# A change to a kernel

A Trainium2 kernel in raw Bass. Each change is traced through the code before it is run; then its result is given, and at the end why.

## The inputs

From the reference program:

~~~python
D_MODEL = 1024
BATCH = 1
SEQ = 1024
DEPTH = 2
DEC_BATCH = 8
DEC_SEQ = 1
PAST_LEN = 256
PAGE_SIZE = 128
N_LAYERS_A = DEPTH // 2
N_LAYERS_B = DEPTH - N_LAYERS_A
HEADS_A = 8
DK_A = 128
DV_A = 128
KEY_W_A = HEADS_A * DK_A
VAL_W_A = HEADS_A * DV_A
QKV_W_A = 2 * KEY_W_A + VAL_W_A
PROJ_W_A = QKV_W_A + VAL_W_A + 2 * HEADS_A
CONV_W = 4
GDN_CHUNK = 64
BRANCH_WINDOWS = (128, 512, 2048)
BRANCH_DILATIONS = (1, 4, 16)
N_BRANCH = 3
HEADS_B = 8
KV_HEADS_B = 2
GQA_B = HEADS_B // KV_HEADS_B
HEAD_DIM_B = 64
Q_W_B = N_BRANCH * HEADS_B * HEAD_DIM_B
KV_W_B = N_BRANCH * 2 * KV_HEADS_B * HEAD_DIM_B
OUT_W_B = HEADS_B * HEAD_DIM_B
Q_BLOCK = 128
D_FF = 4 * D_MODEL
EPS = 1e-6
kernel_name = 'yoco_gdn_dilated_alibi_decoder_step'
_drawn_inputs = setup_inputs
def setup_inputs(seed: int = 0) -> dict:
    key = jax.random.key(seed)
    ks = jax.random.split(key, 24)
    f32 = jnp.float32
    nrm = lambda k, shape, s: jax.random.normal(k, shape, f32) * s
    gain = lambda k, shape: 1.0 + 0.02 * jax.random.normal(k, shape, f32)
    dt = jnp.exp(jax.random.uniform(ks[5], (N_LAYERS_A, HEADS_A), f32, np.log(1e-3), np.log(1e-1)))
    return {
        'x_prompt': nrm(ks[0], (BATCH, SEQ, D_MODEL), 1.0),
        'x_sample': nrm(ks[1], (DEC_BATCH, DEC_SEQ, D_MODEL), 1.0),
        'state_a_rec': nrm(ks[2], (N_LAYERS_A, DEC_BATCH, HEADS_A, DK_A, DV_A), 0.1),
        'state_a_conv': nrm(ks[3], (N_LAYERS_A, DEC_BATCH, CONV_W - 1, QKV_W_A), 1.0),
        'cache_b0_kv': nrm(ks[4], (DEC_BATCH, min(BRANCH_WINDOWS[0], PAST_LEN), 2, KV_HEADS_B, HEAD_DIM_B), 1.0),
        'cache_b1_kv': nrm(ks[6], (DEC_BATCH, min(BRANCH_WINDOWS[1], PAST_LEN), 2, KV_HEADS_B, HEAD_DIM_B), 1.0),
        'cache_b2_kv': nrm(ks[7], (DEC_BATCH, min(BRANCH_WINDOWS[2], PAST_LEN), 2, KV_HEADS_B, HEAD_DIM_B), 1.0),
        'norm_mix': gain(ks[8], (DEPTH, D_MODEL)),
        'norm_mlp': gain(ks[9], (DEPTH, D_MODEL)),
        'w_in_a': nrm(ks[10], (N_LAYERS_A, D_MODEL, PROJ_W_A), D_MODEL ** -0.5),
        'conv_a': nrm(ks[11], (N_LAYERS_A, CONV_W, QKV_W_A), CONV_W ** -0.5),
        'a_log': jnp.log(jax.random.uniform(ks[12], (N_LAYERS_A, HEADS_A), f32, 1.0, 16.0)),
        'dt_bias': dt + jnp.log(-jnp.expm1(-dt)),
        'norm_o_a': gain(ks[13], (N_LAYERS_A, DV_A)),
        'w_out_a': nrm(ks[14], (N_LAYERS_A, VAL_W_A, D_MODEL), VAL_W_A ** -0.5),
        'norm_kv': gain(ks[15], (D_MODEL,)),
        'w_kv': nrm(ks[16], (D_MODEL, KV_W_B), D_MODEL ** -0.5),
        'w_q_b': nrm(ks[17], (N_LAYERS_B, D_MODEL, Q_W_B), D_MODEL ** -0.5),
        'w_o_b': nrm(ks[18], (N_LAYERS_B, OUT_W_B, D_MODEL), OUT_W_B ** -0.5),
        'w_up': nrm(ks[19], (DEPTH, D_MODEL, D_FF), D_MODEL ** -0.5),
        'w_down': nrm(ks[20], (DEPTH, D_FF, D_MODEL), D_FF ** -0.5),
        'norm_final': gain(ks[21], (D_MODEL,)),
    }
def setup_inputs(seed=0):
    import zlib
    import numpy as np
    out = dict(_drawn_inputs(seed))
    spreads = {}
    factors = {'norm_o_a': 4.694, 'norm_kv': 22.384, 'norm_final': 20.314, 'norm_mlp': 3.748}
    for name, (base, spread) in spreads.items():
        noise = np.random.default_rng([zlib.crc32(name.encode()), seed]).standard_normal(out[name].shape)
        drawn = base * np.exp(spread * noise) if base else spread * noise
        out[name] = __import__('jax').numpy.asarray(drawn.astype(out[name].dtype))
    for name, factor in factors.items():
        out[name] = (out[name] * factor).astype(out[name].dtype)
    return out
~~~

## The kernel

This version passes the check below. Parts that the changes do not touch are left out, as marked.

~~~python
from collections import namedtuple
from contextlib import ExitStack, contextmanager
import numpy as np
import concourse.bass as bass
from concourse import mybir
F32 = mybir.dt.float32
F32R = mybir.dt.float32r
BF16 = mybir.dt.bfloat16
ALU = mybir.AluOpType
ACT = mybir.ActivationFunctionType
AXX = mybir.AxisListType.X
P = 128
D_MODEL = 1024
SEQ = 1024
# ... lines 15 to 18 left out
KT = D_MODEL // P
CH = SEQ // P
HALF = 512
NT = SEQ + NS
CUTS = (0, 352, 704, NT)
THIRDS = [slice(CUTS[n], CUTS[n + 1]) for n in range(3)]
HD = 64
# ... lines 26 to 32 left out
NEG = -1.0e30
TAKES = (0, 1, 2, 5, 6, 7)
UW = 4
# ... lines 36 to 66 left out
def tile_of(i):
    b, tile = 2 - i // 8, i % 8
    return b, tile, i % 2, 1 if b == 2 or (b == 1 and tile % 2 == 0) or tile == 0 else 2
# ... lines 70 to 78 left out
    def __init__(self, eng, sem, room=()):
        self.eng, self.sem = eng, sem
# ... lines 81 to 84 left out
    def value(self, name):
        n = self.n.get(name, self.first(name))
        assert n > 0, name
        return n if self.turn is None else n + self.turn * self.per.get(name, 0)
    def skip(self, name, n=1):
        self.n[name] = self.n.get(name, self.first(name)) + n
    def next(self, name, n=1):
        self.skip(name, n)
        return self.value(name)
    def add(self, name, n=1):
        self.skip(name, n)
        self.last = name
        return n
# ... lines 98 to 113 left out
def build(nc, t):
    ctx = ExitStack()
    made = {}
    def sem(name):
        if name not in made:
            made[name] = ctx.enter_context(nc.semaphore(name))
        return made[name]
    offset = [1152]
    def at(name, shape, dt, where=None, word=4):
        size = int(np.prod(shape[1:])) * word
        if where is None:
            place = offset[0]
            offset[0] += -(-size // 32) * 32
        else:
            place = where[0]
            where[0] += -(-size // 32) * 32
            assert where[0] <= where[1], (name, where)
        return nc.alloc_sbuf_tensor_at(name, list(shape), dt, offset=place)
# ... lines 132 to 147 left out
    region = offset[0]
    END = 229368
# ... lines 150 to 205 left out
    assert a[0] <= region + 4 * 3 * (NT + 4)
    slot_2 = 1152 + 2 * UW * HALF * 4
    first_sq = [at(f"first_sq{n}", [P, UW, SEQ], F32, [slot_2 + n * RING * UW * HALF * 4, END]) for n in range(2)]
    s_state = [at(f"s_state{n}", [P, HEADS // 2, NS, P], F32, [slot_2 + n * RING * UW * HALF * 4, END]) for n in range(2)]
    half = UW * NT * 4
    o_in = at("o_in", [P, UW, NT], F32, [x_start + KT * NT * 4, region])
    x_half = [at(f"x_half{n}", [P, UW, NT], F32, [x_start + n * KT * NT * 4 + half, region]) for n in range(2)]
    a = area()
    a[0] += KT * NT * 4
    u_hi = at("u_hi", [P, UW, NT], F32R, a)
    u_lo = at("u_lo", [P, UW, NT], F32R, a)
    relu = at("relu", [P, 352], F32, a)
    a = [region + 2 * KT * NT * 4 + 1408, END]
# ... lines 219 to 224 left out
    prob_t = at("prob_t", [P, 2, 8, P], F32, a)
    bias = at("bias", [P, 8, 2 * P], F32, a)
    o_out = at("o_out", [P, 2, OW], F32, a)
# ... lines 228 to 234 stand in the diff
    s_q = at("s_q", [P, 4 * BRANCH, NS], F32, a)
    dist = at("dist", [P, 3, P], F32, a)
    slopes = at("slopes", [P, BRANCH, 8], F32, a)
    stats = at("stats", [P, 3, 2, 8], F32, a)
    merge_stats = at("merge_stats", [P, 2, 2, 2, 8], F32, a)
    share = at("share", [P, 4, BRANCH, 8], F32, a)
    total = at("total", [P, 5, 8], F32, a)
    prob = at("prob", [P, 2, 8, 2 * P], F32, [(END - 4 * 2 * 8 * 2 * P) // 32 * 32, END])
    assert a[0] <= (END - 4 * 2 * 8 * 2 * P) // 32 * 32
    q_wide = at("q_wide", [P, 4, SEQ], F32, [(END - 4 * 2 * 8 * 2 * P) // 32 * 32, END])
    a = [region + KT * NT * 4 + 4 * 2 * SEQ, END]
    merge = at("merge", [P, 2, 2, 8 * HD], F32, a)
    a = [region + KT * NT * 4 + 4 * (2 * 2 * SEQ + SEQ), END]
    merged = at("merged", [P, 2, 8 * HD], F32, a)
    out_t = [v_feat[:, n, 0:4 * P] for n in (1, 0)]
    part = at("part", [P, 2, 8 * HD], F32, area(region + 4 * CH * P))
    a = [x_start, region]
    x_b = at("x_b", [P, KT, NT], F32, a)
    u_hi_b = at("u_hi_b", [P, UW, NT], F32R, a)
    u_lo_b = at("u_lo_b", [P, UW, NT], F32R, a)
    a = area()
    x_hi_b = at("x_hi_b", [P, KT, NT], F32R, a)
    x_lo_b = at("x_lo_b", [P, KT, NT], F32R, a)
    layers = (Layer(x, x_hi, x_lo, u_hi, u_lo), Layer(x_b, x_hi_b, x_lo_b, u_hi_b, u_lo_b))
    a = [x_start, x_start + KT * NT * 4]
# ... lines 260 to 268 left out
    psum = ctx.enter_context(nc.psum_tensor("psum", [P, 8, HALF], F32))
# ... lines 270 to 272 left out
    halves = [slice(0, HALF), slice(HALF, SEQ)]
# ... lines 274 to 288 left out
    def hc(h):
        return slice(4 * h, 4 * h + 4)
# ... lines 291 to 316 left out
    def _(sp):
        L = Lane(sp, sem, room=["raw_free", "q_tile_free", "merge_free"])
# ... lines 319 to 344 left out
            sp.wait_ge(sem("x_ready"), L.next("x_ready", KT))
            sp.dma_start(t["x_mid"][:, :, THIRDS[third]], x[:, :, THIRDS[third]]
            ).then_inc(sem("x_saved"), L.add("x_saved", 16))
# ... lines 348 to 354 stand in the diff
            third, tile = divmod(n, 4)
            d = DIL[b]
            sp.wait_ge(sem("product_free"), L.next("product_free"))
# ... lines 358 to 360 left out
        def load_query(i):
            b, tile, par, _ = tile_of(i)
# ... lines 363 to 366 left out
            sp.dma_start(q_tile[:, par], t["q"][:, 4 * b:4 * b + 4, tile * P:(tile + 1) * P]
            ).then_inc(sem(f"part{par}_landed"), L.add(f"part{par}_landed", 16))
        def load_merge(c):
            rows = slice(c * P, (c + 1) * P)
            sp.wait_ge(sem("merge_free"), L.next("merge_free"))
            sp.dma_start(merge[:, c % 2], t["att"][rows, :, 0:8 * HD]
            ).then_inc(sem(f"merge{c % 2}_landed"), L.add(f"merge{c % 2}_landed", 16))
            sp.dma_start(merge_stats[:, c % 2].rearrange("p b m s -> p b (m s)"), t["att"][rows, :, 8 * HD:]
            ).then_inc(sem(f"merge{c % 2}_landed"), L.add(f"merge{c % 2}_landed", 16))
        def attention_traffic():
            for part in range(2):
                weight(U_KVQ + 2, part)
            L.skip("x_ready", 4 * KT)
            for third in range(3):
# ... lines 381 to 387 stand in the diff
            for b in (2, 1):
                store_keys(b)
            for part in range(2):
# ... lines 391 to 400 left out
            for step in range(STEPS):
                for unit, part in LOADS.get(step, ()):
                    weight(U_KVQ + unit, part)
                for place in range(3 * step, 3 * step + 3):
                    for n in range(dense_done(place - 2) // KT, dense_done(place - 1) // KT):
                        g, tiles, _, m = dense_product(n)
# ... lines 407 to 445 left out
        for part in range(2):
# ... lines 447 to 466 left out
        for part in range(2):
# ... lines 468 to 483 left out
    def _(act):
        L = Lane(act, sem, room=["square_free"])
        lay = layers[0]
        def split_hi(unit, slot, parts=(0, 1)):
            for part in parts:
                act.wait_ge(sem(f"raw{part}_landed"), L.next(f"raw{part}_landed", 16))
                for k in range(2):
                    done = act.activation(w_hi[:, slot, 2 * part + k], w_raw[:, part, k], ACT.Copy,
                                          scale=gains[:, unit * UW + 2 * part + k:unit * UW + 2 * part + k + 1])
                done.then_inc(sem("weight_half_hi"), L.add("weight_half_hi"))
        def skip(*banks):
            for b in banks:
                L.skip(f"bank{b}_full"), L.skip(f"bank{b}_free")
# ... lines 497 to 504 left out
        def norm_root(third):
# ... lines 506 to 508 left out
            ).then_inc(sem("bank3_free"), L.add("bank3_free"))
# ... lines 510 to 550 left out
        for third, b in enumerate((6, 7, 5)):
            act.wait_ge(sem(f"bank{b}_full"), L.next(f"bank{b}_full"))
            act.activation(ab_feat[:, THIRDS[third]], psum[0:4 * HEADS, b, 0:width(third)], ACT.Copy
            ).then_inc(sem(f"bank{b}_free"), L.add(f"bank{b}_free"))
# ... lines 555 to 560 left out
        act.sem_inc(sem("bank4_free"), L.add("bank4_free"))
# ... lines 562 to 566 left out
        act.activation(dtb[:, 0], dtb[:, 0], ACT.Exp).then_inc(sem("act_order"), L.add("act_order"))
# ... lines 568 to 574 left out
        act.activation(e_pos, g_sum, ACT.Exp).then_inc(sem("act_order"), L.add("act_order"))
        act.activation(e_last, e_last, ACT.Exp).then_inc(sem("act_order"), L.add("act_order"))
# ... lines 577 to 580 left out
        def tap0(head, n, cols):
            act.activation(conv_out(head, n)[:, cols], pre[:, n, cols], ACT.Copy,
                           scale=cw[:, head * 12 + n * 4:head * 12 + n * 4 + 1]
# ... lines 584 to 597 left out
        def front(head):
            last = head == HEADS - 1
            blk = blk_of(head)
            def keys(h):
                for c in range(4 * h, 4 * h + 4):
                    done = act.activation(k_tok[:, c], psum[:, 3 + h, (c % 4) * P:(c % 4 + 1) * P], ACT.Copy,
                                          scale=gt[:, 4, head * CH + c:head * CH + c + 1])
# ... lines 605 to 637 left out
            for h, b in enumerate((4, 6)):
                act.wait_ge(sem(f"bank{b}_full"), L.next(f"bank{b}_full"))
                act.activation(v_conv[:, halves[h]], psum[:, b], ACT.Square
                ).then_inc(sem(f"bank{b}_free"), L.add(f"bank{b}_free"))
            act.wait_ge(sem("bank6_free"), L.value("bank6_free"))
            act.sem_inc(sem("q_squares_ready"), L.add("q_squares_ready"))
            act.wait_ge(sem("product_free"), L.next("product_free", 3))
        def samples_norms():
            act.wait_ge(sem("s_sums_full"), L.next("s_sums_full"))
            act.activation(s_u[:, 0:2], psum[:, 2, 0:2 * HEADS * NS].rearrange("p (k n) -> p k n", k=2), ACT.Sqrt,
                           bias=eps[:, 0:1]).then_inc(sem("s_norms_ready"), L.add("s_norms_ready"))
# ... lines 649 to 651 left out
        def levels(head):
            last = head == HEADS - 1
            for level in range(1, LEVELS + 1):
# ... lines 655 to 670 left out
                if level == 5:
                    act.activation(s_z[:, head], z_g[:, SEQ:NT], ACT.Copy).then_inc(sem("act_order"), L.add("act_order"))
# ... lines 673 to 689 left out
        def recurrence(head):
# ... lines 691 to 720 left out
            act.wait_ge(sem("bank3_free"), L.value("bank3_free"))
# ... lines 722 to 788 left out
        def attention_layer():
# ... lines 790 to 798 left out
            def keep_values(b, h, bank):
                act.wait_ge(sem(f"bank{bank}_full"), L.next(f"bank{bank}_full"))
                act.activation(v_keys[:, b % 2, hc(h)], psum[:, bank].rearrange("p (c n) -> p c n", n=P), ACT.Copy
                ).then_inc(sem(f"bank{bank}_free"), L.add(f"bank{bank}_free"))
# ... lines 803 to 807 left out
            def turned(cur, hs):
                if cur[3] == 2:
                    act.wait_ge(sem("bank5_full"), L.next("bank5_full"))
                    act.activation(prob_t[:, 0, hc(hs)], psum[:, 5].rearrange("p (c n) -> p c n", n=P), ACT.Copy
                    ).then_inc(sem("bank5_free"), L.add("bank5_free"))
            def exps(step, nxt, hs):
# ... lines 814 to 823 stand in the diff
                b, tile, par, _ = cur
                act.wait_ge(sem("out_taken"), L.next("out_taken"))
                if b == 0:
                    return
                for g in range(2):
                    rows = slice(g * HD, (g + 1) * HD)
                    if b == 1:
                        dst = t["att"][:, 0].rearrange("(n r) w -> n r w", r=4)[
                            par * P + g * HD:par * P + (g + 1) * HD, tile // 2:tile // 2 + 1]
                    else:
                        dst = t["att"][:, 1].rearrange("(n r) w -> n r w", r=16)[:, 2 * tile + g:2 * tile + g + 1]
                    act.dma_start(dst, o_out[rows, par].unsqueeze(1)
                    ).then_inc(sem(f"out{par}_stored"), L.add(f"out{par}_stored", 16))
# ... lines 837 to 845 left out
            for step in range(STEPS):
                prev = tile_of(step - 2) if step > 1 else None
                cur = tile_of(step - 1) if 0 < step < 25 else None
                nxt = tile_of(step) if step < 24 else None
# ... lines 850 to 873 left out
                if 17 <= step < 25:
                    act.wait_ge(sem("share_args_ready"), L.next("share_args_ready"))
                    act.activation(share[:, 1], share[:, 0], ACT.Exp).then_inc(sem("shares_ready"), L.add("shares_ready"))
# ... lines 877 to 896 left out
    def _(pool):
        L = Lane(pool, sem)
# ... lines 899 to 914 left out
        for c in range(CH):
            par = c % 2
            big, sums = merge_stats[:, par, :, 0], merge_stats[:, par, :, 1]
            own = stats[:, (16 + c) % 3]
            pool.wait_ge(sem(f"merge{par}_landed"), L.next(f"merge{par}_landed", 32))
# ... lines 920 to 926 left out
            pool.sem_inc(sem("share_args_ready"), L.add("share_args_ready"))
# ... lines 928 to 944 left out
    def _(dve):
        L = Lane(dve, sem, room=["out0_stored", "out1_stored", "head_output_stored", "state_stored"])
        v = dve
        lay = layers[0]
        for name, n in CREDIT.items():
            v.sem_inc(sem(name), n)
# ... lines 951 to 958 left out
        def skip(*banks):
            for b in banks:
                L.skip(f"bank{b}_full"), L.skip(f"bank{b}_free")
        def x_square(third, k):
            total = sq_sums[:, third % 2, 0:width(third)]
            one, two = (sq_part[:, n, 0:width(third)] for n in range(2))
            v.wait_ge(sem("square_ready"), L.next("square_ready"))
            if k == 1:
                v.tensor_tensor(total, one, two, ALU.add).then_inc(sem("square_free"), L.add("square_free", 2))
# ... lines 968 to 977 left out
        def norm_diagonal(third):
            rows = width(third) // 4
            v.wait_ge(sem("bank3_free"), L.next("bank3_free"))
            L.skip("bank3_full")
            v.reciprocal(rs_col[0:rows, third, 1], rs_col[0:rows, third, 0]).then_inc(sem("dve_order"), L.add("dve_order"))
# ... lines 983 to 986 left out
        def norm_scales(third):
            v.wait_ge(sem("bank4_full"), L.next("bank4_full"))
            v.tensor_copy(rs[:, THIRDS[third]], psum[:, 4, 0:width(third)]
            ).then_inc(sem("bank4_free"), L.add("bank4_free"))
# ... lines 991 to 1026 left out
        v.tensor_tensor(w_ab[:], w_ab[:], b3(g_ab[:], KT, 2 * HEADS), ALU.mult).then_inc(sem("dve_order"), L.add("dve_order"))
        v.wait_ge(sem(L.last), L.value(L.last))
        v.tensor_copy(w_ab_split[:, :, 0], w_ab[:]).then_inc(sem("dve_order"), L.add("dve_order"))
# ... lines 1030 to 1046 left out
        ).then_inc(sem("dve_order"), L.add("dve_order"))
# ... lines 1048 to 1050 left out
        for k in range(1, KT):
# ... lines 1052 to 1054 left out
                v.wait_ge(sem("dve_order"), L.value("dve_order"))
            mark = "sample_squares_ready" if k == KT - 1 else "dve_order"
# ... lines 1057 to 1060 left out
        v.memset(pre[:, :, 0:3], 0.0).then_inc(sem("dve_order"), L.add("dve_order"))
        v.wait_ge(sem("bank4_free"), L.next("bank4_free"))
        L.skip("bank4_full")
        v.reciprocal(rs_tok[:, 1], rs_tok[:, 0]).then_inc(sem("dve_order"), L.add("dve_order"))
        v.wait_ge(sem("dve_order"), L.value("dve_order"))
        v.tensor_tensor(sq[:, 0].rearrange("p (c n) -> p c n", n=P), o3(ident[:], CH), b3(rs_tok[:, 1], CH), ALU.mult
        ).then_inc(sem("rs_wide_ready"), L.add("rs_wide_ready"))
        v.reciprocal(s_rs, s_rs).then_inc(sem("dve_order"), L.add("dve_order"))
        v.wait_ge(sem("dve_order"), L.value("dve_order"))
        skip(6, 7)
        v.wait_ge(sem("bank5_free"), L.next("bank5_free"))
        L.skip("bank5_full")
        v.tensor_tensor(s_ab[:], ab_feat[:, SEQ:], s_rs[0:4 * HEADS], ALU.mult).then_inc(sem("dve_order"), L.add("dve_order"))
        v.wait_ge(sem("dve_order"), L.value("dve_order"))
# ... lines 1075 to 1080 left out
        v.tensor_tensor(three[0], turned[:, 0], o3(rs_tok[:, 1], HEADS), ALU.mult).then_inc(sem("dve_order"), L.add("dve_order"))
        v.tensor_tensor(three[1], turned[:, 1], o3(rs_tok[:, 1], HEADS), ALU.mult
        ).then_inc(sem("bank5_free"), L.add("bank5_free"))
        v.wait_ge(sem("bank5_free"), L.value("bank5_free"))
        v.tensor_tensor(three[1], three[1], b3(dtb[:, 1], HEADS, CH), ALU.add).then_inc(sem("dve_order"), L.add("dve_order"))
        v.wait_ge(sem("bank5_full"), L.next("bank5_full"))
        wide = psum[:, 5, 0:P].rearrange("p (m h n) -> p m h n", m=2, n=NS)
        v.tensor_copy(s_three[0], wide[:, 0]).then_inc(sem("dve_order"), L.add("dve_order"))
        v.tensor_tensor(s_three[1], wide[:, 1], b3(dtb[:, 1], HEADS, NS), ALU.add
        ).then_inc(sem("bank5_free"), L.add("bank5_free"))
        v.wait_ge(sem("dve_order"), L.value("dve_order"))
        v.wait_ge(sem("bank5_free"), L.value("bank5_free"))
# ... lines 1093 to 1097 left out
        v.wait_ge(sem("bank4_free"), L.value("bank4_free"))
# ... lines 1099 to 1102 left out
        v.tensor_scalar(ab[:, 0], ab[:, 0], 1.0, None, ALU.add).then_inc(sem("dve_order"), L.add("dve_order"))
# ... lines 1104 to 1106 left out
        v.reciprocal(beta, ab[:, 0, 0:64]).then_inc(sem("dve_order"), L.add("dve_order"))
        v.reciprocal(s_gate[:, 0], s_three[0]).then_inc(sem("dve_order"), L.add("dve_order"))
        v.scalar_tensor_tensor(ab[:, 2], ab[:, 4], -1.0, ab[:, 3], ALU.add, ALU.subtract
        ).then_inc(sem("dve_order"), L.add("dve_order"))
        v.wait_ge(sem("softplus_log_ready"), L.next("softplus_log_ready"))
        v.wait_ge(sem(L.last), L.value(L.last))
        v.tensor_tensor(ab[:, 5], ab[:, 5], ab[:, 2], ALU.subtract).then_inc(sem("dve_order"), L.add("dve_order"))
        v.wait_ge(sem(L.last), L.value(L.last))
        v.scalar_tensor_tensor(ab[:, 5], ab[:, 1], 0.0, ab[:, 5], ALU.max, ALU.add
        ).then_inc(sem("dve_order"), L.add("dve_order"))
        v.wait_ge(sem(L.last), L.value(L.last))
        v.scalar_tensor_tensor(s_three[3], s_three[5], -1.0, b3(dtb[:, 0], HEADS, NS), ALU.mult, ALU.mult
        ).then_inc(sem("dve_order"), L.add("dve_order"))
# ... lines 1120 to 1125 left out
        v.tensor_copy(g_sum, psum[:, 4, 0:64]).then_inc(sem("bank4_free"), L.add("bank4_free"))
        v.wait_ge(sem("bank7_full"), L.next("bank7_full"))
        v.tensor_copy(e_last, psum[:, 7, 0:64]).then_inc(sem("bank7_free"), L.add("bank7_free"))
        v.wait_ge(sem("bank4_free"), L.value("bank4_free"))
# ... lines 1130 to 1133 left out
        v.tensor_scalar(e_neg, e_pos, -1.0, None, ALU.mult).then_inc(sem("dve_order"), L.add("dve_order"))
        v.tensor_scalar(g_sum, g_sum, -1.0, None, ALU.mult).then_inc(sem("dve_order"), L.add("dve_order"))
        v.wait_ge(sem(L.last), L.value(L.last))
        v.tensor_copy(g_keep[:], ab[:, 3, 0:64]).then_inc(sem("dve_order"), L.add("dve_order"))
        v.wait_ge(sem(L.last), L.value(L.last))
        def tap(head, n, j, cols):
            out = conv_out(head, n)[:, cols]
            mark = "taps_ready" if j == 3 else "dve_order"
# ... lines 1142 to 1153 left out
            ).then_inc(sem("dve_order"), L.add("dve_order"))
# ... lines 1155 to 1161 left out
        def samples_squares():
            v.wait_ge(sem("s_silu_ready"), L.next("s_silu_ready"))
            for n in range(2):
                out = s_u[:, 2 + n].rearrange("p (h n) -> p h n", n=NS)
                mark = "s_squares_ready" if n else "dve_order"
# ... lines 1167 to 1169 left out
            v.reciprocal(s_u[:, 0:2], s_u[:, 0:2]).then_inc(sem("dve_order"), L.add("dve_order"))
# ... lines 1171 to 1173 left out
                v.tensor_tensor(out, raw, out, ALU.mult).then_inc(sem("dve_order"), L.add("dve_order"))
            v.wait_ge(sem(L.last), L.value(L.last))
            v.tensor_copy(s_u[:, 6:8].rearrange("p k n -> p (k n)").rearrange("p (b m n) -> p m b n", b=4, m=2),
                          s_u[:, 0:2].rearrange("p m (b n) -> p m b n", b=4)).then_inc(sem("dve_order"), L.add("dve_order"))
# ... lines 1178 to 1183 left out
            ).then_inc(sem("dve_order"), L.add("dve_order"))
            v.wait_ge(sem("dve_order"), L.value("dve_order"))
# ... lines 1186 to 1190 left out
            v.tensor_tensor(s_u[:, 3, cols], psum[:, 2, 16:32], gate(1)[:, cols], ALU.mult).then_inc(sem("dve_order"), L.add("dve_order"))
            v.tensor_tensor(s_u[:, 4, cols], psum[:, 2, 0:16], gate(1)[:, cols], ALU.mult
            ).then_inc(sem("dve_order"), L.add("dve_order"))
            v.wait_ge(sem("dve_order"), L.value("dve_order"))
# ... lines 1195 to 1197 left out
            v.tensor_tensor(three, s_qkv[:, :, 2], three, ALU.subtract).then_inc(sem("dve_order"), L.add("dve_order"))
            v.wait_ge(sem(L.last), L.value(L.last))
            v.tensor_tensor(s_u[:, 5], s_u[:, 3], gate(0), ALU.mult).then_inc(sem("dve_order"), L.add("dve_order"))
            v.wait_ge(sem(L.last), L.value(L.last))
            v.tensor_tensor(s_u[:, 2], psum[:, 2, 256:320], s_u[:, 5], ALU.mult).then_inc(sem("dve_order"), L.add("dve_order"))
            v.wait_ge(sem(L.last), L.value(L.last))
            v.tensor_tensor(s_u[:, 4], s_u[:, 4], s_u[:, 2], ALU.add).then_inc(sem("dve_order"), L.add("dve_order"))
# ... lines 1205 to 1210 left out
            v.reciprocal(s_u[:, 6], s_u[:, 6]).then_inc(sem("dve_order"), L.add("dve_order"))
            v.wait_ge(sem(L.last), L.value(L.last))
            v.scalar_tensor_tensor(s_u[:, 4], s_u[:, 4], float(P) ** -0.5, s_u[:, 6], ALU.mult, ALU.mult
            ).then_inc(sem("dve_order"), L.add("dve_order"))
            v.wait_ge(sem(L.last), L.value(L.last))
            v.tensor_tensor(s_og[:].rearrange("p h n -> p (h n)"), s_u[:, 4], s_z[:].rearrange("p h n -> p (h n)"), ALU.mult
            ).then_inc(sem("dve_order"), L.add("dve_order"))
        def samples_update(u):
# ... lines 1219 to 1225 left out
            mark = "s_state_ready" if h else "s_half_ready"
# ... lines 1227 to 1246 left out
            v.tensor_copy(x_hi[:, 0:UW, SEQ:], own).then_inc(sem("dve_order"), L.add("dve_order"))
# ... lines 1248 to 1273 left out
        def front(head):
# ... lines 1275 to 1277 left out
            hs = slice(head * CH, (head + 1) * CH)
# ... lines 1279 to 1281 left out
            for h in range(2):
                v.wait_ge(sem("k_squares_ready"), L.next("k_squares_ready"))
                mark = "k_sums_ready" if h else "dve_order"
# ... lines 1285 to 1310 left out
            for p, b in enumerate((3, 6, 4, 5)):
                v.wait_ge(sem(f"bank{b}_full"), L.next(f"bank{b}_full"))
                both = psum[:, b].rearrange("p (c m n) -> p m c n", m=2, n=P)
                two = slice(2 * p, 2 * p + 2)
# ... lines 1315 to 1407 left out
        def recurrence(head):
            last = head == HEADS - 1
            nxt = head + 1
# ... lines 1411 to 1447 left out
            for c in range(CH):
# ... lines 1449 to 1451 left out
                ).then_inc(sem("bank4_free"), L.add("bank4_free"))
# ... lines 1453 to 1455 left out
                ).then_inc(sem("bank5_free"), L.add("bank5_free"))
# ... lines 1457 to 1459 left out
                ).then_inc(sem("bank3_free"), L.add("bank3_free"))
# ... lines 1461 to 1575 left out
        def attention_layer():
# ... lines 1577 to 1580 left out
            def take(b, tiles, tile, third, n, bank, wide=False):
                d = DIL[b]
                w = prompt_width(third)
                def by_class(ap):
                    return ap.rearrange("p (r i) -> p i r", r=d)[:, prompt(third, d)]
                src = psum[:, bank, 0:w].rearrange("p (i r) -> p i r", r=d)
                scale = rs[:, prompt(third)].rearrange("p (i r) -> p i r", r=d)
# ... lines 1588 to 1597 stand in the diff
                    v.scalar_tensor_tensor(by_class(q_wide[:, tile]), src, HD ** -0.5, scale, ALU.mult, ALU.mult
                    ).then_inc(sem(mark), L.add(mark))
                else:
# ... lines 1601 to 1603 left out
                    v.scalar_tensor_tensor(q_stage[:, n % 2, 0:w].rearrange("p (r i) -> p i r", r=d), src, HD ** -0.5,
                                           scale, ALU.mult, ALU.mult).then_inc(sem(mark), L.add(mark))
# ... lines 1606 to 1611 left out
            def kv_ready():
                v.wait_ge(sem("dve_order"), L.value("dve_order"))
                v.wait_ge(sem("product_free"), L.value("product_free"))
                v.sem_inc(sem("kv_ready"), L.add("kv_ready"))
            for n in range(12):
                stage_begin(n)
                if n in (1, 6):
                    split_lo(U_KVQ + 2 + (n == 6), 2 + (n == 6))
# ... lines 1620 to 1629 stand in the diff
                if n in (1, 6):
                    split_lo(U_KVQ + 4 + (n == 6), (n == 6) * 1)
                third, tile = divmod(n, 4)
                take(2, 4, tile, third, n, TAKES[n % 6], True)
            def bias_of(b):
                v.wait_ge(sem(L.last), L.value(L.last))
                for kt, which in (((0, 0), (1, 1)) if b < 2 else ((1, 2),)):
# ... lines 1637 to 1660 stand in the diff
                ).then_inc(sem("bank6_free"), L.add("bank6_free"))
            def outputs(step, prev):
                par = prev[2]
                v.wait_ge(sem(f"out{par}_stored"), L.next(f"out{par}_stored", 32))
                v.tensor_copy(o_out[:, par, 8 * HD:], stats[:, (step - 2) % 3].rearrange("p m s -> p (m s)")
# ... lines 1666 to 1668 left out
                v.tensor_copy(o_out[:, par, 0:8 * HD], psum[:, 7]).then_inc(sem("out_taken"), L.add("out_taken"))
            def chunk_maxima(c):
                par = c % 2
                big = merge_stats[:, par, :, 0]
                v.wait_ge(sem(f"merge{par}_landed"), L.next(f"merge{par}_landed", 32))
                v.tensor_tensor(total[:, 0], big[:, 0], big[:, 1], ALU.min).then_inc(sem("dve_order"), L.add("dve_order"))
                v.wait_ge(sem("dve_order"), L.value("dve_order"))
                v.tensor_tensor(total[:, 1], total[:, 0], stats[:, (16 + c) % 3, 0], ALU.min
# ... lines 1677 to 1692 left out
            def merge_low(c):
                toks = slice(c * P, (c + 1) * P)
                v.wait_ge(sem("merge_hi_ready"), L.next("merge_hi_ready"))
                v.tensor_tensor(u_lo_b[:, :, toks], psum[:, 0].rearrange("p (c n) -> p c n", n=P), f(u_hi_b[:, :, toks]),
                                ALU.subtract).then_inc(sem("bank0_free"), L.add("bank0_free"))
# ... lines 1698 to 1723 left out
            def samples_outputs():
# ... lines 1725 to 1731 left out
                v.sem_inc(sem("decode_done"), L.add("decode_done"))
# ... lines 1733 to 1744 left out
            def drain(place):
                for n in range(dense_done(place - 2) // KT, dense_done(place - 1) // KT):
                    g, tiles, _, m = dense_product(n)
# ... lines 1748 to 1753 left out
            for step in range(STEPS):
                prev = tile_of(step - 2) if step > 1 else None
                cur = tile_of(step - 1) if 0 < step < 25 else None
                nxt = tile_of(step) if step < 24 else None
                if step == 0:
                    v.wait_ge(sem("small_landed"), L.next("small_landed", 32))
                    v.wait_ge(sem("x_saved"), L.next("x_saved", 16 * 3))
                if step == 11:
                    v.wait_ge(sem("kv_stored"), L.next("kv_stored", 16 * 6))
# ... lines 1763 to 1770 stand in the diff
                    weights()
                drain(3 * step)
                if step == 14:
                    samples_queries()
# ... lines 1775 to 1782 stand in the diff
                elif prev:
                    merge_output(step - 18)
# ... lines 1785 to 1822 left out
    def _(pe):
        L = Lane(pe, sem, room=["product_free", "out_taken"] + [f"bank{b}_free" for b in range(8)])
# ... lines 1825 to 1850 left out
        def transposes(bank, pairs, began=None):
            pe.wait_ge(sem(f"bank{bank}_free"), L.next(f"bank{bank}_free"))
# ... lines 1853 to 1859 left out
            done.then_inc(sem(f"bank{bank}_full"), L.add(f"bank{bank}_full"))
        def norm_sums(third):
            rows = width(third) // 4
            pe.wait_ge(sem("square_free"), L.next("square_free", KT))
            pe.wait_ge(sem("bank3_free"), L.next("bank3_free"))
# ... lines 1865 to 1868 left out
        def norm_wide(third):
            rows = width(third) // 4
            pe.wait_ge(sem("rs_wide_ready"), L.next("rs_wide_ready"))
            pe.wait_ge(sem("bank4_free"), L.next("bank4_free"))
# ... lines 1873 to 1900 left out
        def dense(head, first, last):
            for m in range(first, last):
# ... lines 1903 to 1909 left out
                if k == 0 and bank > 2:
                    L.skip("product_free")
                    pe.wait_ge(sem(f"bank{bank}_free"), L.next(f"bank{bank}_free"))
# ... lines 1913 to 1919 left out
        for b in (6, 7, 5):
            pe.wait_ge(sem(f"bank{b}_free"), L.next(f"bank{b}_free"))
        pe.wait_ge(sem("w_ab_ready"), L.next("w_ab_ready"))
        for k in range(KT):
# ... lines 1924 to 1928 left out
            for third, b in enumerate((6, 7, 5)):
# ... lines 1930 to 1932 left out
                if k == KT - 1:
                    done.then_inc(sem(f"bank{b}_full"), L.add(f"bank{b}_full"))
# ... lines 1935 to 1938 left out
        pe.wait_ge(sem("bank4_free"), L.next("bank4_free"))
# ... lines 1940 to 1945 left out
        for b in (6, 7):
            pe.wait_ge(sem(f"bank{b}_free"), L.next(f"bank{b}_free"))
            L.skip(f"bank{b}_free", -1)
        pe.wait_ge(sem("bank5_free"), L.next("bank5_free"))
# ... lines 1950 to 1954 left out
        for h, b in enumerate((4, 7)):
            pe.wait_ge(sem(f"bank{b}_free"), L.next(f"bank{b}_free"))
            mm(psum[:, b], ones[:], sq[:, 0, halves[h]], start=True, stop=True
            ).then_inc(sem(f"bank{b}_full"), L.add(f"bank{b}_full"))
        pe.wait_ge(sem("s_wide_ready"), L.next("s_wide_ready"))
        pe.wait_ge(sem("bank5_free"), L.next("bank5_free"))
# ... lines 1961 to 1964 left out
        for n, w in ((4, tri), (7, ones)):
            pe.wait_ge(sem(f"bank{n}_free"), L.next(f"bank{n}_free"))
            mm(psum[:, n, 0:64], w[:], ab[:, 3, 0:64], start=True, stop=True
            ).then_inc(sem(f"bank{n}_full"), L.add(f"bank{n}_full"))
# ... lines 1969 to 2008 left out
        def front(head):
# ... lines 2010 to 2012 left out
            def scores(p, b):
                pe.wait_ge(sem(f"bank{b}_free"), L.next(f"bank{b}_free"))
                for c in (2 * p, 2 * p + 1):
                    lo = (c % 2) * 2 * P
# ... lines 2017 to 2071 left out
        def quads(bank, at_col, lhs, rhs):
            for p in range(CH // 2):
                cols = slice(at_col + p * HD, at_col + (p + 1) * HD)
                for r, rows in enumerate((top, bottom)):
                    for c, out in enumerate((top, bottom)):
                        done = mm(psum[out, bank + r, cols], lhs[rows, c, p], rhs(rows, c, p), start=True, stop=True,
                                  tile_position=(r * HD, c * HD))
# ... lines 2079 to 2089 left out
        def last_corner():
            for c in range(CH):
                done = mm(psum[top, 6, c * HD:(c + 1) * HD], corner[:, c], inv_t[bottom, c, HD:P], start=True, stop=True,
                          tile_position=(HD, 0))
# ... lines 2094 to 2144 left out
        def recurrence(head):
# ... lines 2146 to 2156 left out
            for c in range(CH):
# ... lines 2158 to 2160 left out
                for b, lhs in ((4, k), (6, q)):
                    pe.wait_ge(sem(f"bank{b}_free"), L.next(f"bank{b}_free"))
                    mm(psum[:, b, 0:P], lhs[:, toks], state[:], start=True, stop=True
                    ).then_inc(sem(f"bank{b}_full"), L.add(f"bank{b}_full"))
# ... lines 2165 to 2169 left out
                pe.wait_ge(sem("bank5_free"), L.next("bank5_free"))
# ... lines 2171 to 2174 left out
                pe.wait_ge(sem("bank3_free"), L.next("bank3_free"))
# ... lines 2176 to 2239 left out
        def attention_layer():
# ... lines 2241 to 2280 left out
            def output_step(m):
# ... lines 2282 to 2284 left out
                if k == 0:
# ... lines 2286 to 2291 left out
                    if tile == 0:
                        pe.wait_ge(sem("bank0_free"), 1 + (3, 6, 8)[third])
# ... lines 2294 to 2301 left out
                if k == UW - 1:
                    done.then_inc(sem("product_full"), L.add("product_full"))
            def scores(nxt, hs):
# ... lines 2305 to 2320 stand in the diff
                for kt in range(2 - nk, 2):
                    transposes(5 + kt, [prob[:, par, n, kt * P:(kt + 1) * P] for n in range(4 * hs, 4 * hs + 4)],
                               began if kt == 1 else None)
            def apply(cur):
                b, tile, par, nk = cur
                for kt in range(2 - nk, 2):
                    pe.wait_ge(sem(f"bank{5 + kt}_free"), L.next(f"bank{5 + kt}_free")), L.skip(f"bank{5 + kt}_free", -1)
                pe.wait_ge(sem("out_taken"), L.next("out_taken"))
                for kt in range(2 - nk, 2):
                    turned = prob_t[:, kt].rearrange("p (j g) c -> p g j c", g=2)
                    for g in range(2):
                        rows = slice(g * HD, (g + 1) * HD)
                        done = mm(psum[rows, 7].rearrange("p (j c) -> p j c", j=4), v_keys[:, b % 2, tile + kt - 1, rows],
                                  turned[:, g], start=kt == 2 - nk, stop=kt == 1, tile_position=(0, g * HD))
# ... lines 2335 to 2348 left out
            def samples_scores():
                pe.wait_ge(sem("s_keys_ready"), L.next("s_keys_ready", 9))
                pe.wait_ge(sem("bank1_free"), L.next("bank1_free"))
                for n in range(NS):
                    rows, lo = slice(n % 4 * 32, n % 4 * 32 + 32), n // 4 * 256
# ... lines 2354 to 2371 left out
            for step in range(STEPS):
                cur = tile_of(step - 1) if 0 < step < 25 else None
                nxt = tile_of(step) if step < 24 else None
# ... lines 2375 to 2398 left out
                if step < 23:
                    scores(tile_of(step + 1), 0)
# ... lines 2401 to 2409 left out
            for m in range(output_done(3 * STEPS), 96):
                if m == 40:
                    for free in ("bank6_free", "out_taken"):
                        pe.wait_ge(sem(free), L.next(free)), L.skip(free, -1)
# ... lines 2414 to 2421 stand in the diff
        mlp(True)
        attention_layer()
        mlp(False)
# ... lines 2425 to 2428 left out
def pack(i):
# ... lines 2430 to 2476 left out
    def keys(kv):
# ... lines 2478 to 2539 left out
~~~

## The check

Each version is built for the chip and then run in the instruction-level simulator with its race detector on. The run must end, and the outputs must be finite and agree with the reference within bounds. A version can fail by a data race, a semaphore race, a deadlock, NaN or inf, wrong values, a read of memory that it has not written, or a refusal by the build. The simulator fills memory that was never written with NaN and refuses most reads of bytes that still belong to an earlier tile.

## Change 1, to the kernel above

~~~diff
--- before.py
+++ after.py
@@ -228,7 +228,7 @@
     q_tile = at("q_tile", [P, 2, 4, P], F32, a)
     assert a[0] <= region + KT * NT * 4
     a = area(region + KT * NT * 4)
-    k_mask = at("k_mask", [P, 2, 2, SEQ], F32, a)
+    k_feat = at("k_feat", [P, 2, SEQ], F32, a)
     v_feat = at("v_feat", [P, 2, SEQ], F32, a)
     q_stage = at("q_stage", [P, 2, CUTS[1]], F32, a)
     s_kv = at("s_kv", [P, 2 * BRANCH, NS], F32, a)
@@ -348,7 +348,7 @@
         def store_keys(b):
             for g in range(2):
                 rows = slice(g * HD, (g + 1) * HD)
-                sp.dma_start(t["p_k"][rows, b], k_mask[rows, b % 2, g]
+                sp.dma_start(t["p_k"][rows, b], k_feat[rows, b % 2]
                 ).then_inc(sem("kv_stored"), L.add("kv_stored", 16))
             sp.dma_start(t["p_v"][:, b], v_feat[:, b % 2]).then_inc(sem("kv_stored"), L.add("kv_stored", 16))
         def store_query(b, n):
@@ -381,7 +381,7 @@
                 save_x(third)
             for part in range(2):
                 weight(U_KVQ + 3, part)
-            sp.wait_ge(sem("k_zeroed"), L.next("k_zeroed"))
+            sp.wait_ge(sem("k_begun"), L.next("k_begun"))
             for dst, name in ((dist, "dist"), (slopes, "slopes")):
                 sp.dma_start(dst[:], t[name]).then_inc(sem("small_landed"), L.add("small_landed", 16))
             sp.wait_ge(sem("kv_ready"), L.next("kv_ready"))
@@ -814,10 +814,9 @@
                 _, _, par, nk = nxt
                 at_stats = stats[:, step % 3]
                 cols = slice((2 - nk) * P, 2 * P)
-                skip(*((3, 4) if nk == 2 else (3 + hs,)))
-                act.wait_ge(sem("max_ready"), L.next("max_ready"))
                 for n in range(4 * hs, 4 * hs + 4):
-                    act.activation(prob[:, par, n, cols], prob[:, par, n, cols], ACT.Exp,
+                    act.wait_ge(sem("max_ready"), L.next("max_ready"))
+                    act.activation(prob[:, par, n, cols], prob[:, par, n, cols], ACT.Exp, scale=-1.0,
                                    bias=at_stats[:, 0, n:n + 1], accum_out=at_stats[:, 1, n:n + 1]
                     ).then_inc(sem("probs_ready"), L.add("probs_ready"))
             def store_outputs(cur):
@@ -1588,10 +1587,7 @@
                 mark = "dve_order" if third == 2 else "product_free"
                 v.wait_ge(sem("product_full"), L.next("product_full"))
                 if tiles == 2 and tile == 0:
-                    for g in range(2):
-                        rows = slice(g * HD, (g + 1) * HD)
-                        done = v.tensor_tensor(by_class(k_mask[rows, b % 2, g]), src[rows], scale[rows], ALU.mult)
-                        done.then_inc(sem(mark if g else "dve_order"), L.add(mark if g else "dve_order"))
+                    v.tensor_tensor(by_class(k_feat[:, b % 2]), src, scale, ALU.mult).then_inc(sem(mark), L.add(mark))
                 elif tiles == 2:
                     v.tensor_tensor(by_class(v_feat[:, b % 2]), src, scale, ALU.mult).then_inc(sem(mark), L.add(mark))
                 elif wide:
@@ -1620,10 +1616,8 @@
                 third, tile = divmod(n, 4)
                 take(2 - tile // 2, 2, tile % 2, third, n, TAKES[n % 6])
                 if n == 0:
-                    for g in range(2):
-                        v.memset(k_mask[(1 - g) * HD:(2 - g) * HD, :, g], 0.0).then_inc(sem("dve_order"), L.add("dve_order"))
                     v.wait_ge(sem(L.last), L.value(L.last))
-                    v.sem_inc(sem("k_zeroed"), L.add("k_zeroed"))
+                    v.sem_inc(sem("k_begun"), L.add("k_begun"))
             kv_ready()
             skip(3, 4, 3, 4)
             for n in range(12):
@@ -1637,24 +1631,15 @@
                     v.tensor_tensor(bias[:, :, kt * P:(kt + 1) * P], o3(dist[:, which], 8), b3(slopes[:, b], 8),
                                          ALU.mult).then_inc(sem("dve_order"), L.add("dve_order"))
                 v.wait_ge(sem(L.last), L.value(L.last))
-            def biased(nxt, hs):
+            def biased(step, nxt, hs):
                 _, _, par, nk = nxt
-                if nk == 1:
-                    v.wait_ge(sem(f"bank{3 + hs}_full"), L.next(f"bank{3 + hs}_full"))
-                    v.tensor_tensor(prob[:, par, hc(hs), P:2 * P], psum[:, 3 + hs].rearrange("p (n c) -> p n c", n=4),
-                                    bias[:, hc(hs), P:2 * P], ALU.add).then_inc(sem(f"bank{3 + hs}_free"), L.add(f"bank{3 + hs}_free"))
-                    return
-                for j in (2 * hs, 2 * hs + 1):
-                    v.wait_ge(sem(f"bank{3 + j % 2}_full"), L.next(f"bank{3 + j % 2}_full"))
-                    two = slice(2 * j, 2 * j + 2)
-                    v.tensor_tensor(prob[:, par, two], psum[:, 3 + j % 2].rearrange("p (g c) -> p g c", g=2),
-                                    bias[:, two], ALU.add).then_inc(sem(f"bank{3 + j % 2}_free"), L.add(f"bank{3 + j % 2}_free"))
-            def maxima(step, nxt, hs):
-                _, _, par, nk = nxt
-                for j in range(2):
-                    v.wait_ge(sem(f"bank{3 + j}_free"), L.value(f"bank{3 + j}_free"))
-                v.tensor_reduce(stats[:, step % 3, 0, hc(hs)], prob[:, par, hc(hs), (2 - nk) * P:2 * P], AXX, ALU.max,
-                                negate=True).then_inc(sem("max_ready"), L.add("max_ready"))
+                cols = slice((2 - nk) * P, 2 * P)
+                v.wait_ge(sem("scores_full"), L.next("scores_full"))
+                for n in range(4 * hs, 4 * hs + 4):
+                    lo = n % 4 // 2 * nk * P
+                    done = v.tensor_tensor_reduce(prob[:, par, n, cols], psum[:, 3 + n % 2, lo:lo + nk * P], bias[:, n, cols],
+                                                  -1.0, -NEG, ALU.add, ALU.min, stats[:, step % 3, 0, n:n + 1])
+                    done.then_inc(sem("max_ready"), L.add("max_ready"))
             def turned(hs):
                 v.wait_ge(sem("bank6_full"), L.next("bank6_full"))
                 v.tensor_copy(prob_t[:, 1, hc(hs)], psum[:, 6].rearrange("p (c n) -> p c n", n=P)
@@ -1763,8 +1748,7 @@
                 if step in (0, 8, 16):
                     bias_of(nxt[0])
                 if nxt:
-                    biased(nxt, 0)
-                    maxima(step, nxt, 0)
+                    biased(step, nxt, 0)
                 if cur:
                     turned(0)
                 if 18 <= step < 26:
@@ -1775,8 +1759,7 @@
                 if step == 16:
                     samples_keys()
                 if nxt:
-                    biased(nxt, 1)
-                    maxima(step, nxt, 1)
+                    biased(step, nxt, 1)
                 drain(3 * step + 1)
                 if prev and prev[0]:
                     outputs(step, prev)
@@ -2305,16 +2288,21 @@
                 b, tile, par, nk = nxt
                 if hs == 0:
                     pe.wait_ge(sem(f"part{par}_landed"), L.next(f"part{par}_landed", 16))
-                keys = k_mask[:, b % 2, :, (tile + 1 - nk) * P:(tile + 1) * P]
+                cols = slice((tile + 1 - nk) * P, (tile + 1) * P)
+                if nxt == tile_of(0) and hs == 0:
+                    for free in ("bank3_free", "bank4_free"):
+                        pe.wait_ge(sem(free), L.next(free)), L.skip(free, -1)
+                else:
+                    pe.wait_ge(sem("max_ready"), L.next("max_ready", 4))
                 for j in (2 * hs, 2 * hs + 1):
-                    bank = hs if nk == 1 else j % 2
-                    if nk == 2 or j % 2 == 0:
-                        pe.wait_ge(sem(f"bank{3 + bank}_free"), L.next(f"bank{3 + bank}_free"))
-                    lo = (j % 2) * 2 * P if nk == 1 else 0
-                    done = mm(psum[:, 3 + bank, lo:lo + 2 * nk * P].rearrange("p (g c) -> p g c", g=2), q_tile[:, par, j], keys,
-                              start=True, stop=True)
-                    if nk == 2 or j % 2:
-                        done.then_inc(sem(f"bank{3 + bank}_full"), L.add(f"bank{3 + bank}_full"))
+                    lo = j % 2 * nk * P
+                    for g in range(2):
+                        rows = slice(g * HD, (g + 1) * HD)
+                        for h in range(2):
+                            part = slice(h * HD, (h + 1) * HD)
+                            done = mm(psum[part, 3 + g, lo:lo + nk * P], q_tile[rows, par, j, part], k_feat[rows, b % 2, cols],
+                                      start=True, stop=True, tile_position=(g * HD, h * HD))
+                done.then_inc(sem("scores_full"), L.add("scores_full"))
             def turn(cur, hs, began):
                 _, _, par, nk = cur
                 pe.wait_ge(sem("probs_ready"), L.next("probs_ready", 4))
@@ -2414,8 +2402,9 @@
                 if m == 44:
                     merge_turn(CH - 1)
                 if m == 48:
-                    for free in ("bank5_free", "bank0_free", "bank3_free", "bank4_free"):
+                    for free in ("bank5_free", "bank0_free"):
                         pe.wait_ge(sem(free), L.next(free)), L.skip(free, -1)
+                    pe.wait_ge(sem("max_ready"), L.next("max_ready", 4))
                 output_step(m)
                 if m % UW == UW - 1:
                     stage_end(*divmod(m // UW, 8))
~~~

### Trace

1. Hunks in order.
- Allocation: `k_mask` [P,2,2,SEQ] becomes `k_feat` [P,2,SEQ], so `v_feat` and all that is bump-allocated behind it move.
- `store_keys` reads `k_feat[rows, b % 2]`.
- SP waits on `k_begun` in place of `k_zeroed`.
- ACT `exps`: no bank skip, one `max_ready` wait per head, `scale=-1.0`.
- DVE `take`: one full-width key write.
- Memsets removed, `k_begun` incremented.
- `biased` fuses the maximum by `tensor_tensor_reduce`, waits `scores_full`, increments `max_ready` per head; `maxima` goes.
- Two call-site hunks pass `step`.
- PE `scores`: tiled matmuls into banks 3 and 4, gated by `max_ready`.
- At m == 48, bank 3/4 waits become `max_ready`.

2. Allocation, in bytes from R = `region + KT * NT * 4`. NS is 8, since `psum[:, 5, 0:P]` splits as m=2, 8 heads, NS.
Before: `k_mask` 0..16384, `v_feat` 16384..24576, `q_stage` 24576..27392, small tensors above.
After: `k_feat` 0..8192; `v_feat` 8192..16384; `q_stage` (2·352·4 = 2816) 16384..19200; `s_kv` (192) to 19392; `s_q` (384) to 19776; `dist` (1536) to 21312; `slopes` (96) to 21408; `stats` (192) to 21600; `merge_stats` (256) to 21856; `share` (384) to 22240; `total` (160) to 22400.
The total shrinks, so the assert against the `prob` offset cannot newly fail.

3. Do any fixed-offset overlays depend on the old layout? `merge` is placed at `region + KT * NT * 4 + 4 * 2 * SEQ` = R+8192, 8192 bytes long. Before, that was exactly `k_mask[:, 1]`, branch 1's masked keys, dead once branch 0 runs. Now it is the whole of `v_feat`.
`merged` is placed at `4 * (2 * 2 * SEQ + SEQ)` = R+20480, 4096 bytes long. Before, that was `v_feat[:, 1]`. Now slot 0, 20480..22528, covers the tail of `dist` and all of `slopes`, `stats`, `merge_stats`, `share` and `total`. Neither overlay line is in the diff.

4. Are those small tensors alive while `merged` is written? The DVE loop calls `merge_output(step - 18)` under `elif prev`, from step 18 on. Step 18 still has `nxt` = tile 18, as `nxt` exists for step < 24. Just before it, `biased(18, nxt, 1)` writes `stats[:, 0, 0, 4:8]` and raises `max_ready`. ACT then runs `act.activation(..., bias=at_stats[:, 0, n:n + 1], accum_out=at_stats[:, 1, n:n + 1])` on those bytes. Pool reads `own = stats[:, (16 + c) % 3]` and `merge_stats`; ACT reads `share[:, 0]` and writes `share[:, 1]`; SP lands later chunks in `merge_stats`.
The body of `merge_output` is left out, but `merged` has no other evident producer stage than the merge of chunk c, and its two slots alternate by the naming of the neighbouring buffers. Slot 0 therefore receives 2048 bytes per partition on top of live state during steps 18 to 25.

5. Could an existing wait order that? The printed waits around it, `merge_free`, `share_args_ready`, `shares_ready`, `max_ready`, `probs_ready`, were placed for `merge`, `stats` and `share` as separate bytes. For head 7 of tile 18, ACT's exp waits only for `max_ready`, and the printed DVE code waits for nothing from that exp before going on to the merge. DVE and ACT are separate instruction streams synchronised only by semaphores, as the Trainium skill's architecture page states. So a `merged` write and ACT's read of `stats` (and its accumulator write) have no printed ordering edge. If a left-out wait did order some pair, the overwritten running maxima and sums of tiles still to be merged would still be destroyed.

6. The other overlay: `merge` over `v_feat`. Branch 0's values go to `v_feat[:, 0]` in the loop, and `kv_stored` is awaited at step 11. The chunk loads serve merges from step 17 or 18. Their exact step is left out, so whether values are still being turned is not decided here. `out_t` is also cut from `v_feat` and now lies inside `merge`: `out_t[0]` at 12288..14336 and `out_t[1]` at 8192..10240. That adds possible conflict with SP's loads, with its users unseen.

7. `k_begun`: after the first take, L.last is `product_free` (third 0), so the wait covers that DVE write. It stands at the same point in the DVE stream as the old `k_zeroed`. Both halves of `k_feat` are now written by `take` over three thirds, and each `scores` matmul contracts only the 64 rows of its own key head, so no zero fill is needed. This place closes.

8. `scores` layout: head n = 2j+g goes to bank 3+g at column `j % 2 * nk * P`; the reader uses `3 + n % 2` and `n % 4 // 2 * nk * P`, the same place. For nk=2, j odd: columns 256..512, one bank exactly. Row tiles 0 and 64 go to different banks, which avoids the row-tile collision of the Trainium skill's PSUM page. Column tiles h write partitions 0..63 and 64..127, matching the query slice `part`. Each matmul is its own complete group; a later `start=True` clears bits, not data.

9. Counts: 24 tiles × 2 halves = 48 calls. The first peeks at banks 3 and 4; call k after it waits `max_ready` ≥ 4k, so call 47 waits 188, and m == 48 waits 192 = 48·4. ACT waits one per head, also 192. The bank 3/4 adds on PE, DVE and the ACT skip all vanish together, so later counters stay equal. No deadlock appears.

10. Arithmetic: prob = -(score + bias), the minimum seeded with 1e30 is minus the maximum, and Exp with scale -1 and that bias gives exp(s - max). DVE takes one PSUM tensor input, which is legal. The Trainium skill does not give the rules of `tensor_tensor_reduce`; nothing printed contradicts its operands. Reuse of `prob` slot par is covered by `turned(1)` of tile step-2, which waits `bank6_full` after its transposes.

11. Weighing: the score path holds up, but the 8192-byte shift leaves `merge` and `merged` at stale offsets. `merged` slot 0 lands on `stats`, `share`, `total` and `merge_stats` while ACT, Pool and SP use them. The race detector would most likely report an unordered overlapping access first; corrupted softmax statistics would follow as wrong values or NaN. The forecast is a data race.

Verdict before the run: it fails with a data race (chance of passing: 4 in 100).

### Result

The version read memory that it had not written, or went out of bounds.

~~~text
RuntimeError: Attempt to read data for sbuf tensor merge_143 (id: 100) accessed memory that's potentially conflicting with
  - v_feat_131 (line 131, 
~~~

## Trying a fix

Steps 3 and 6 found it: `merge_143`, at R+8192, lies on the shifted `v_feat_131`, named by the message before it is cut at "(line 131, ". Restoring 8192 bytes behind `k_feat` repairs `merge` and `merged` together and frees `merge`'s bytes; moving `merge` alone leaves `merged` wrong.

~~~diff
--- before.py
+++ after.py
@@ -230,4 +230,5 @@
     a = area(region + KT * NT * 4)
     k_feat = at("k_feat", [P, 2, SEQ], F32, a)
+    a[0] += 4 * 2 * SEQ
     v_feat = at("v_feat", [P, 2, SEQ], F32, a)
     q_stage = at("q_stage", [P, 2, CUTS[1]], F32, a)
~~~

`k_feat` ends at R+8192, `merge` fills 8192..16384 alone, and `v_feat` is back at 16384, with `merged` on its second half from 20480. `total` ends at 30592, as in the passing kernel, so the space asserts hold. The compact keys and fused maxima stay. The remaining risk is a fault hidden behind the first, in the rounding or ordering of `scores` and `biased`, or a left-out `q_tile_free` use; steps 8 and 9 support those counts and places. Chance of passing: 86 in 100.

The patched version passed the check.

The run confirms that 8192 bytes of padding behind `k_feat` cure the overlap; the patched version was not run on a chip. It does not show by itself that `merged` on `stats` would have failed, since one added line moved both overlaps away. In the try, `merge` has its bytes alone only among the tiles allocated one after another from R: `u_hi` and `x_lo_b` are placed from `area()`, whose body is left out, and if that starts at `region` they cover the same bytes, as in the passing kernel. The code that reads `merge`, and the calls that write branch 0's values, are left out, so the try rests on the message for the conflict in use. No wait is added, and the compact keys and fused maxima stay. The patch gives up the 8192 bytes by which everything behind `k_feat` had moved down, and both literal offsets remain.

## Why change 1 failed

The rule comes from the check's text: most reads of bytes that still belong to an earlier tile are refused. Before the change, the bytes under `merge` were `k_mask[:, 1]`, branch 1's keys, out of use by the merge; that protected the same offset line.

The load fills all of `merge[:, c % 2]` before its landed wait, so the likely order is that a late `v_feat` write, of branch 0's values or through `out_t`, came between that load and a `merge` read. This order is inferred: the message names the two tiles but not the write, and the lines that would settle it are left out. On a chip the two tiles would share the same SBUF bytes and overwrite each other, so wrong data is expected there (not run).

The trace in hindsight. Step 6 had the overlay that the run stopped at, but left it undecided, and step 11 ranked the `merged` overlap first and forecast a data race, which is not what the run reported. One point bears on the ranking. The check states that most reads of bytes still belonging to an earlier tile are refused, so a live overlay can stop there rather than in the race detector. Step 11 never tested that class.

The second fault, `merged` slot 0 over `stats`, `share`, `total` and `merge_stats`, is right by arithmetic in the failing version, but no run showed it. The patched version does not have it: `merged` lies again on `v_feat[:, 1]`, 20480..24576. The score path that steps 8 to 10 closed stands unchanged in the patched version.

To carry over. When a resized buffer shifts later allocations, recompute every overlay placed by a literal offset and list which tile now owns those bytes and whether it is still written or read while the overlaid tile is in use. Where the check refuses reads of another tile's bytes, weigh that outcome at the first read of an overlaid tile before forecasting a race.
